# Final layer norm tail: vector-only normalisation with half-row stores from the sync queue, and a pivoted one-matmul row statistic for the last expert's rows

A Trainium2 kernel in Tile, reviewed for correctness before it was run.

## The reference

~~~python
import jax, jax.numpy as jnp
from jax import lax
import numpy as np
D_MODEL = 2048
BATCH = 1
SEQ = 256
DEPTH = 1
PLE_DIM = 256
R_HEADS = 16
R_HEAD = 64
R_WIDTH = R_HEADS * R_HEAD
DECAY_LORA = 64
AAA_LORA = 64
GATE_LORA = 160
R_GN_EPS = 64e-5
RWKV_COLS = 3 * R_WIDTH + DECAY_LORA + AAA_LORA + GATE_LORA
M_HEADS = 8
M_QK = 64
M_V = 128
M_WIDTH = M_HEADS * M_V
CONV_K = 4
CHUNK = 128
M_NORM_EPS = 1e-6
MLSTM_COLS = 2 * M_HEADS * M_QK + 2 * M_WIDTH + 2 * M_HEADS
GATE_COLS = 2 * D_MODEL
IN_COLS = RWKV_COLS + MLSTM_COLS + GATE_COLS
N_GROUPS = 4
EXPERTS_PER_GROUP = 8
N_EXPERTS = N_GROUPS * EXPERTS_PER_GROUP
TOP_K = 2
D_EXPERT = 512
MOE_BLOCK = 128
LN_EPS = 1e-5
ALPHA = (2 * DEPTH) ** 0.25
BETA = (8 * DEPTH) ** -0.25
kernel_name = 'hybrid_rwkv7_mlstm_hmoe_block'
F32 = jnp.float32
def _split(t, sizes):
    return jnp.split(t, np.cumsum(sizes)[:-1].tolist(), axis=-1)
def _layer_norm(x, w, b):
    xf = x.astype(F32)
    mu = xf.mean(-1, keepdims=True)
    var = jnp.square(xf - mu).mean(-1, keepdims=True)
    return ((xf - mu) * lax.rsqrt(var + LN_EPS) * w + b).astype(x.dtype)
def _head_norm(y, eps):
    mu = y.mean(-1, keepdims=True)
    var = jnp.square(y - mu).mean(-1, keepdims=True)
    return (y - mu) * lax.rsqrt(var + eps)
def _causal_conv(t, w, b):
    seq = t.shape[1]
    tp = jnp.pad(t, ((0, 0), (CONV_K - 1, 0), (0, 0)))
    return b + sum(w[j] * tp[:, j:j + seq] for j in range(CONV_K))
def _rwkv7_scan(r, decay, k, v, kk, a):
    bsz, _, h, n = r.shape
    def step(state, inp):
        r_t, w_t, k_t, v_t, kk_t, a_t = inp
        s_kk = jnp.einsum('bhvk,bhk->bhv', state, kk_t)
        state = (state * w_t[:, :, None, :]
                 - s_kk[..., None] * (kk_t * a_t)[:, :, None, :]
                 + v_t[..., None] * k_t[:, :, None, :])
        return state, jnp.einsum('bhvk,bhk->bhv', state, r_t)
    xs = tuple(jnp.moveaxis(t, 1, 0) for t in (r, decay, k, v, kk, a))
    _, ys = lax.scan(step, jnp.zeros((bsz, h, n, n), F32), xs)
    return jnp.moveaxis(ys, 0, 1)
def _rwkv7_mixer(z, mu, w0, w_w2, a0, w_a2, w_g2, k_k, k_a, r_k, lnx_w, lnx_b):
    bsz, seq, _ = z.shape
    z_prev = jnp.pad(z, ((0, 0), (1, 0), (0, 0)))[:, :-1]
    z = z + mu * (z_prev - z)
    r, k, v, zw, za, zg = _split(z, [R_WIDTH, R_WIDTH, R_WIDTH, DECAY_LORA, AAA_LORA, GATE_LORA])
    w = -jax.nn.softplus(-(w0 + jnp.tanh(zw) @ w_w2).astype(F32)) - 0.5
    decay = jnp.exp(-jnp.exp(w))
    a = jax.nn.sigmoid((a0 + za @ w_a2).astype(F32))
    g = jax.nn.sigmoid(zg) @ w_g2
    heads = lambda t: t.astype(F32).reshape(bsz, seq, R_HEADS, R_HEAD)
    r, k, v, decay, a = heads(r), heads(k), heads(v), heads(decay), heads(a)
    kk = k * k_k.astype(F32).reshape(R_HEADS, R_HEAD)
    kk = kk / jnp.maximum(jnp.sqrt(jnp.sum(kk * kk, -1, keepdims=True)), 1e-12)
    k = k * (1.0 + (a - 1.0) * k_a.astype(F32).reshape(R_HEADS, R_HEAD))
    y = _rwkv7_scan(r, decay, k, v, kk, a)
    y = _head_norm(y, R_GN_EPS).reshape(bsz, seq, R_WIDTH) * lnx_w + lnx_b
    bonus = (jnp.sum(r * k * r_k.astype(F32), -1, keepdims=True) * v).reshape(bsz, seq, R_WIDTH)
    return ((y + bonus) * g).astype(z.dtype)
def _mlstm_chunkwise(q, k, v, i_pre, log_f):
    bsz, h, seq, dqk = q.shape
    dv = v.shape[-1]
    nc = seq // CHUNK
    def chunks(t):
        return jnp.moveaxis(t.reshape(t.shape[:2] + (nc, CHUNK) + t.shape[3:]), 2, 0)
    causal = jnp.tril(jnp.ones((CHUNK, CHUNK), bool))
    def step(carry, inp):
        c_st, n_st, m_st = carry
        q_c, k_c, v_c, i_c, f_c = inp
        a = jnp.cumsum(f_c, -1)
        a_tot = a[..., -1]
        d = jnp.where(causal, a[..., :, None] - a[..., None, :] + i_c[..., None, :], -jnp.inf)
        inter = a + m_st[..., None]
        m_t = jnp.maximum(inter, d.max(-1))
        s = jnp.einsum('bhtd,bhsd->bhts', q_c, k_c) * jnp.exp(d - m_t[..., None])
        ie = jnp.exp(inter - m_t)
        num = (ie[..., None] * jnp.einsum('bhtd,bhde->bhte', q_c, c_st)
               + jnp.einsum('bhts,bhse->bhte', s, v_c))
        den = ie * jnp.einsum('bhtd,bhd->bht', q_c, n_st) + s.sum(-1)
        h_c = num / jnp.maximum(jnp.abs(den), jnp.exp(-m_t))[..., None]
        gl = a_tot[..., None] - a + i_c
        m_new = jnp.maximum(a_tot + m_st, gl.max(-1))
        sc = jnp.exp(a_tot + m_st - m_new)
        ge = jnp.exp(gl - m_new[..., None])
        c_st = sc[..., None, None] * c_st + jnp.einsum('bhs,bhsd,bhse->bhde', ge, k_c, v_c)
        n_st = sc[..., None] * n_st + jnp.einsum('bhs,bhsd->bhd', ge, k_c)
        return (c_st, n_st, m_new), h_c
    init = (jnp.zeros((bsz, h, dqk, dv), F32), jnp.zeros((bsz, h, dqk), F32),
            jnp.full((bsz, h), -jnp.inf, F32))
    _, hs = lax.scan(step, init, tuple(chunks(t) for t in (q, k, v, i_pre, log_f)))
    return jnp.moveaxis(hs, 0, 2).reshape(bsz, h, seq, dv)
def _mlstm_mixer(z, conv_w, conv_b, i_bias, f_bias, mh_w):
    bsz, seq, _ = z.shape
    qk, v, ig, fg, o = _split(z, [2 * M_HEADS * M_QK, M_WIDTH, M_HEADS, M_HEADS, M_WIDTH])
    qk = jax.nn.silu(_causal_conv(qk, conv_w, conv_b))
    q, k = _split(qk, [M_HEADS * M_QK, M_HEADS * M_QK])
    heads = lambda t, d: t.astype(F32).reshape(bsz, seq, M_HEADS, d).transpose(0, 2, 1, 3)
    q, k, v = heads(q, M_QK), heads(k, M_QK) * M_QK ** -0.5, heads(v, M_V)
    i_pre = (ig + i_bias).astype(F32).transpose(0, 2, 1)
    log_f = jax.nn.log_sigmoid((fg + f_bias).astype(F32)).transpose(0, 2, 1)
    h = _mlstm_chunkwise(q, k, v, i_pre, log_f)
    h = _head_norm(h, M_NORM_EPS).transpose(0, 2, 1, 3).reshape(bsz, seq, M_WIDTH) * mh_w
    return (jax.nn.sigmoid(o) * h).astype(z.dtype)
def _hier_moe(xf, w_rg, b_rg, w_re, b_re, w_gate, w_up, w_down):
    n, d = xf.shape
    lg = (xf @ w_rg).astype(F32) + b_rg
    g_sel = jnp.argmax(lg, -1)
    g_w = jnp.take_along_axis(jax.nn.softmax(lg, -1), g_sel[:, None], -1)
    le = ((xf @ w_re).astype(F32) + b_re).reshape(n, N_GROUPS, EXPERTS_PER_GROUP)
    le = jnp.take_along_axis(le, g_sel[:, None, None], 1)[:, 0]
    top_l, top_i = lax.top_k(le, TOP_K)
    wts = jax.nn.softmax(top_l, -1) * g_w
    eid = (g_sel[:, None] * EXPERTS_PER_GROUP + top_i).reshape(-1)
    tok = jnp.repeat(jnp.arange(n, dtype=jnp.int32), TOP_K)
    wt = wts.reshape(-1)
    order = jnp.argsort(eid)
    eid_s, tok_s, wt_s = eid[order], tok[order], wt[order]
    counts = jnp.bincount(eid, length=N_EXPERTS)
    start = jnp.cumsum(counts) - counts
    padded = ((counts + MOE_BLOCK - 1) // MOE_BLOCK) * MOE_BLOCK
    pend = jnp.cumsum(padded)
    pstart = pend - padded
    n_rows = TOP_K * n
    dest = pstart[eid_s] + (jnp.arange(n_rows) - start[eid_s])
    nb = -(-n_rows // MOE_BLOCK) + N_EXPERTS
    rows = nb * MOE_BLOCK
    tok_rows = jnp.zeros((rows,), jnp.int32).at[dest].set(tok_s)
    wt_rows = jnp.zeros((rows,), F32).at[dest].set(wt_s)
    blk_e = jnp.minimum(jnp.searchsorted(pend, jnp.arange(nb) * MOE_BLOCK, side='right'),
                        N_EXPERTS - 1)
    def one_block(args):
        t_idx, e = args
        xb = xf[t_idx]
        hb = jax.nn.silu(xb @ w_gate[e]) * (xb @ w_up[e])
        return hb @ w_down[e]
    out = lax.map(one_block, (tok_rows.reshape(nb, MOE_BLOCK), blk_e)).reshape(rows, d)
    out = out * wt_rows[:, None].astype(out.dtype)
    return jnp.zeros_like(xf).at[tok_rows].add(out)
def setup_inputs(seed: int = 0) -> dict:
    key = jax.random.key(seed)
    ks = iter(jax.random.split(key, 40))
    nrm = lambda shape, s: s * jax.random.normal(next(ks), shape, F32)
    uni = lambda shape, lo, hi: jax.random.uniform(next(ks), shape, F32, lo, hi)
    L, D = DEPTH, D_MODEL
    col_scale = jnp.concatenate([
        jnp.ones((2 * R_WIDTH,), F32), jnp.full((R_WIDTH,), BETA, F32),
        jnp.ones((RWKV_COLS - 3 * R_WIDTH + 2 * M_HEADS * M_QK,), F32),
        jnp.full((M_WIDTH,), BETA, F32),
        jnp.ones((2 * M_HEADS + M_WIDTH + GATE_COLS,), F32)])
    return {
        'x': nrm((BATCH, SEQ, D), 1.0),
        'p': nrm((L, BATCH, SEQ, PLE_DIM), 1.0),
        'w_in': nrm((L, D, IN_COLS), D ** -0.5) * col_scale,
        'mu_shift': uni((L, RWKV_COLS), 0.0, 1.0),
        'w0': uni((L, R_WIDTH), -6.0, -1.0),
        'w_w2': nrm((L, DECAY_LORA, R_WIDTH), 0.5 * DECAY_LORA ** -0.5),
        'a0': nrm((L, R_WIDTH), 0.1),
        'w_a2': nrm((L, AAA_LORA, R_WIDTH), 0.5 * AAA_LORA ** -0.5),
        'w_g2': nrm((L, GATE_LORA, R_WIDTH), GATE_LORA ** -0.5),
        'k_k': 0.85 + nrm((L, R_WIDTH), 0.05),
        'k_a': 1.0 + nrm((L, R_WIDTH), 0.05),
        'r_k': nrm((L, R_HEADS, R_HEAD), 0.1),
        'lnx_w': 1.0 + nrm((L, R_WIDTH), 0.05),
        'lnx_b': nrm((L, R_WIDTH), 0.01),
        'conv_w': nrm((L, CONV_K, 2 * M_HEADS * M_QK), CONV_K ** -0.5),
        'conv_b': nrm((L, 2 * M_HEADS * M_QK), 0.01),
        'i_bias': nrm((L, M_HEADS), 0.1),
        'f_bias': uni((L, M_HEADS), 3.0, 6.0),
        'mh_w': 1.0 + nrm((L, M_WIDTH), 0.05),
        'b_gate': nrm((L, GATE_COLS), 0.01),
        'w_br': nrm((L, R_WIDTH, D), BETA * R_WIDTH ** -0.5),
        'w_bm': nrm((L, M_WIDTH, D), BETA * M_WIDTH ** -0.5),
        'w_out': nrm((L, D, D), BETA * D ** -0.5),
        'ln1_w': 1.0 + nrm((L, D), 0.05),
        'ln1_b': nrm((L, D), 0.01),
        'w_rg': nrm((L, D, N_GROUPS), D ** -0.5),
        'b_rg': nrm((L, N_GROUPS), 0.01),
        'w_re': nrm((L, D, N_EXPERTS), D ** -0.5),
        'b_re': nrm((L, N_EXPERTS), 0.01),
        'w_gate': nrm((L, N_EXPERTS, D, D_EXPERT), BETA * D ** -0.5),
        'w_up': nrm((L, N_EXPERTS, D, D_EXPERT), BETA * D ** -0.5),
        'w_down': nrm((L, N_EXPERTS, D_EXPERT, D), BETA * D_EXPERT ** -0.5),
        'w_pg': nrm((L, D, D), D ** -0.5),
        'w_ple': nrm((L, PLE_DIM, D), BETA * PLE_DIM ** -0.5),
        'ln2_w': 1.0 + nrm((L, D), 0.05),
        'ln2_b': nrm((L, D), 0.01),
    }
def reference(x, p, w_in, mu_shift, w0, w_w2, a0, w_a2, w_g2, k_k, k_a, r_k, lnx_w, lnx_b,
              conv_w, conv_b, i_bias, f_bias, mh_w, b_gate, w_br, w_bm, w_out, ln1_w, ln1_b,
              w_rg, b_rg, w_re, b_re, w_gate, w_up, w_down, w_pg, w_ple, ln2_w, ln2_b):
    bsz, seq, d = x.shape
    for i in range(DEPTH):
        u = x @ w_in[i]
        u_r, u_m, u_g = _split(u, [RWKV_COLS, MLSTM_COLS, GATE_COLS])
        y_r = _rwkv7_mixer(u_r, mu_shift[i], w0[i], w_w2[i], a0[i], w_a2[i], w_g2[i],
                           k_k[i], k_a[i], r_k[i], lnx_w[i], lnx_b[i])
        y_m = _mlstm_mixer(u_m, conv_w[i], conv_b[i], i_bias[i], f_bias[i], mh_w[i])
        g_r, g_m = _split(u_g + b_gate[i], [d, d])
        mix = (jax.nn.sigmoid(g_r) * (y_r @ w_br[i])
               + jax.nn.sigmoid(g_m) * (y_m @ w_bm[i])) @ w_out[i]
        x = _layer_norm(ALPHA * x + mix, ln1_w[i], ln1_b[i])
        moe = _hier_moe(x.reshape(bsz * seq, d), w_rg[i], b_rg[i], w_re[i], b_re[i],
                        w_gate[i], w_up[i], w_down[i]).reshape(bsz, seq, d)
        ple = jax.nn.sigmoid(x @ w_pg[i]) * (p[i] @ w_ple[i])
        x = _layer_norm(ALPHA * x + moe + ple, ln2_w[i], ln2_b[i])
    return x
_drawn_inputs = setup_inputs
def setup_inputs(seed=0):
    import zlib
    import numpy as np
    out = dict(_drawn_inputs(seed))
    spreads = {}
    factors = {'w_w2': 8.0,
     'a0': 8.0,
     'w_a2': 3.299,
     'k_k': 40.226,
     'k_a': 8.0,
     'r_k': 5.023,
     'lnx_w': 8.0,
     'lnx_b': 64.0,
     'conv_b': 8.0,
     'i_bias': 64.0,
     'f_bias': 37.872,
     'mh_w': 8.0,
     'b_gate': 8.0,
     'ln1_b': 5.394,
     'b_rg': 64.0,
     'b_re': 64.0,
     'ln2_b': 5.816}
    for name, (base, spread) in spreads.items():
        noise = np.random.default_rng([zlib.crc32(name.encode()), seed]).standard_normal(out[name].shape)
        drawn = base * np.exp(spread * noise) if base else spread * noise
        out[name] = __import__('jax').numpy.asarray(drawn.astype(out[name].dtype))
    for name, factor in factors.items():
        out[name] = (out[name] * factor).astype(out[name].dtype)
    return out
~~~

## The kernel before

This version passed the check below.

Parts that the change does not touch are left out, as marked.

~~~python
import math
from collections import deque
from contextlib import ExitStack, nullcontext
import numpy as np
import concourse.bass as bass
import concourse.tile as tile
from concourse import mybir
from concourse._compat import with_exitstack
FT = mybir.dt.float32
FR = mybir.dt.float32r
I32 = mybir.dt.int32
AF = mybir.ActivationFunctionType
OP = mybir.AluOpType
AX = mybir.AxisListType
ENG = mybir.EngineType
D = 2048
T = 256
NE = 32
ALPHA = 2.0 ** 0.25
CDEC = math.exp(-0.5)
_VEC = {}
_n = 0
# ... lines 23 to 27 left out
NVEC = _n
_CST = {}
# ... lines 30 to 35 left out
NCST = _n
# ... lines 37 to 47 left out
    i = p % 64
    k = np.arange(64)[None, :]
    put("eye64", i == k)
    put("nm1", -1.0 * ((i % 2 == 0) & (k == i + 1)))
    put("m64", np.concatenate([i < k, i <= k], 1))
    put("lv", np.concatenate([((i // b) % 2 == 1) & (k // b == i // b - 1) for b in (2, 4, 8, 16, 32)], 1))
    put("eye32", p % 32 == np.arange(32)[None, :])
    put("io32", np.broadcast_to(np.arange(32) - 1.0e4, (128, 32)))
    put("row4", 4 * (p + 128 * np.arange(2)[None, :]) - 4096)
    put("tile", p // 32 + 4096)
    return c
def _selectors():
    s = np.zeros((128, 8, 128), np.float32)
    for h in range(8):
        s[h::64, h, :] = 1.0
    return s.reshape(128, 1024)
PG_AT = (3, 4, 5, 7, 8, 11, 12, 14, 15, 16)
RANK = [0, 1, 22, 25, 15, 16, 10, 9, 12, 5, 17, 11, 7, 8, 20, 19, 13, 3, 18, 14, 2, 26, 23, 6, 28, 4, 27, 21, 29, 24,
        30, 31]
N_32, N_64, N_96 = 17, 9, 7
NPG = 206
AHEAD, FAR = 4, 10
SPARE = 12
SPARE_0 = 6
LN2_POOL = (0, 2, 4, 6)
LAST_N = 5
FILL = {0: 38, 4: 38, 5: 36, 7: 40, 8: 57, 9: 36, 11: 48, 12: 82, 13: 20, 16: 57, 17: 36, 19: 3, 23: 57}
SPARE_L = 5
HOOK_W = (-4, 2, 8, 14, 20, 26)
Y_LV = (2, 2, 1, 1, 1, 1, 1, 1, 1, 1)
Y_BA = 3
Y_END = (2, 2, 2, 1, 1, 1, 1, 1, 1, 1, 3, 1, 1, 1, 1, 1, 1)
Y_PRO = (1, 1, 1, 2, 1, 1, 2, 2, 1, 1, 1, 1, 1, 2, 1, 2)
ORDER = (("m", 0, 0, 1, 2), ("m", 1, 2), ("g", 0), ("m", 1, 0, 1), ("g", 1, 2, 3, 4), ("m", 2, 2, 0, 1), ("g", 5, 6),
         ("m", 3, 2), ("m", 3, 0, 1), ("g", 7, 8, 9, 10, 11, 12, 13, 14, 15))
def _carve(t, off, *dims, p0=0, p1=128):
    n = int(np.prod(dims))
    ap = t[p0:p1, off:off + n]
    if len(dims) > 1:
        names = "abcde"[:len(dims)]
        ap = ap.rearrange("p (%s) -> p %s" % (" ".join(names), " ".join(names)),
                          **{m: d for m, d in zip(names, dims)})
    return ap
@with_exitstack
def hybrid_block(ctx: ExitStack, tc: tile.TileContext, xt, xp, vec, cst, sel8, rows, ln1c, pt, w_lora, w_rkv, w_qk,
                 w_mv, w_o, w_gt, lw, lg1, w_br, w_bm, w_out, ifb, w_rt, b_rt, w_gu0, w_gu2, w_dn, w_pg, out):
    nc = tc.nc
    pe, act, dve, pool, sp = nc.tensor, nc.scalar, nc.vector, nc.gpsimd, nc.sync
    mm = pe.matmul
    sb = ctx.enter_context(tc.tile_pool(name="sb", bufs=1))
    ps = ctx.enter_context(tc.tile_pool(name="ps", bufs=1, space=bass.MemoryType.PSUM))
    dr = ctx.enter_context(tc.tile_pool(name="dr", bufs=1, space=bass.MemoryType.DRAM))
    ctx.enter_context(tc.manual_schedule())
    rowsM = dr.tile([1, 2048], FT, name="rowsM")
    def bank2():
        return ps.tile([128, 2, 512], FT, name="dps", tag="d", bufs=2)
    def bank():
        return ps.tile([128, 512], FT, name="mps", tag="m", bufs=4)
    def big(i, dt=FT):
        return sb.tile([128, 4096], dt, name=f"B{i}", tag=f"B{i}")
    B = [big(i, FR if i in (2, 7, 8, 9, 11) else FT) for i in range(12)]
    M = sb.tile([128, 1024], FT, name="M")
    C = sb.tile([128, NCST - 128], FT, name="C")
    V = sb.tile([128, NVEC], FT, name="V")
    V1 = sb.tile([128, 35], FT, name="V1")
    sm = sb.tile([128, 160], FT, name="sm")
    def passing(dt=FT):
        return sb.tile([128, 1280], dt, name="R", tag="R")
# ... lines 116 to 127 left out
    xraw = _carve(B[3], 0, 16, 256)
    eps_r = sm[:, 0:1]
    eps_m = sm[:, 1:2]
    eps_l = sm[:, 2:3]
    one_c = sm[:, 3:4]
    dve.memset(eps_r, 64e-5)
    dve.memset(eps_m, 1e-6)
    dve.memset(eps_l, 1e-5)
    dve.memset(one_c, 1.0)
    lwt = _carve(M, 0, 512)
    lg1t = _carve(M, 512, 128)
# ... lines 139 to 144 left out
    def steps_of(u, srcs, ks):
        kind, _, ncol, _, _ = units[u]
        n = 2 if kind == "T" else 1
        for k in range(ks.start, ks.stop, 2 * n):
            loads.append((ncol, srcs[:, k:k + 2 * n, :]))
            subs.extend([(u, k, len(loads) - 1), (u, k + n, len(loads) - 1)])
    def unit(kind, srcs, nk, ncol, mv, evac):
        units.append((kind, nk, ncol, mv, evac))
        if srcs is not None:
            steps_of(len(units) - 1, srcs, range(nk))
    def load_x(a, b, q_):
        q_.dma_start(xraw[:, a:b], xt[:, a:b])
    def issue(n, q_=sp):
        while state["dma"] < min(n, len(loads)):
            i = state["dma"]
# ... lines 160 to 162 left out
            for o in range(0, src.shape[1], step_):
                n_ = slice(o, o + step_)
                q_.dma_start(dst[:, n_], src[:, n_])
                if not i and not o:
                    load_x(2, 4, sp)
            state["dma"] += 1
            if i in between:
# ... lines 170 to 176 left out
    def split(n, now):
        while state["split"] < min(n, len(subs)):
            i = state["split"]
            u, k, d = subs[i]
            open_ = [j for j in range(len(slots)) if used[j] < now and fits[j](u)]
            if not open_:
                assert i > now
                break
# ... lines 185 to 190 left out
            act.activation(h, src, AF.Copy)
            dve.tensor_tensor(l, src, h.bitcast(FT), op=OP.subtract)
            if second:
                issue(d + 5)
# ... lines 195 to 197 left out
    def empty(n=1, every=False):
        while n and evacs:
# ... lines 200 to 202 left out
            except StopIteration:
                evacs.pop(0)
        assert n or not evacs or not every
    def advance():
        empty()
        if not mixers:
            return
        if clock["wait"] > 0:
# ... lines 211 to 228 left out
    def run(hi):
        i = state["sub"]
        while i < len(subs) and subs[i][0] < hi:
            u, k, _ = subs[i]
            kind, nk, ncol, mv, evac = units[u]
            if i in at_step:
                at_step[i]()
# ... lines 236 to 239 left out
            h, l = slot_of.pop(i)
            while mv is of_y and free["y"] < k // 2:
                advance()
            first, last = k == 0, k + (2 if kind == "T" else 1) == nk
            if kind == "T":
                for k in (k, k + 1):
                    x, o = mv(k), (k % 2) * ncol
                    for c in range(ncol // 128):
                        w = slice(o + c * 128, o + c * 128 + 128)
                        mm(pt_[:, c], h[:, w], x.rearrange("p a t -> p (a t)"), start=k == 0, stop=False)
                        mm(pt_[:, c, :256], l[:, w], x[:, 0], start=False, stop=k == nk - 1)
            else:
                x = mv(k)
                mh, ml = x[:, 0], x[:, 1]
                def block(tb, mh=mh, ml=ml, h=h, l=l, first=first, last=last, o=pt_):
                    o, ts_ = o[:, tb, :], slice(tb * 128, tb * 128 + 128)
                    mm(o, mh[:, ts_], h, start=first, stop=False)
                    mm(o, ml[:, ts_], h, start=False, stop=False)
# ... lines 258 to 283 left out
    Q = _carve(F1, 1560, 4, 2, 64)
# ... lines 285 to 320 left out
    def shift_mix(dst, src, mu, omu):
        act.activation(dst, src, AF.Identity, bias=0.0, scale=omu)
        dve.scalar_tensor_tensor(dst[:, 1:], src[:, :255], mu, dst[:, 1:], op0=OP.mult, op1=OP.add)
    def shift_chunks(dst, src, mu, omu):
        s = src.rearrange("p (j n) -> p j n", n=64)
        act.activation(dst, s, AF.Identity, bias=0.0, scale=omu)
        dve.scalar_tensor_tensor(dst[:, :, 1:], s[:, :, :63], mu, dst[:, :, 1:], op0=OP.mult, op1=OP.add)
        dve.scalar_tensor_tensor(dst[:, 1:, :1], s[:, :3, 63:], mu, dst[:, 1:, :1], op0=OP.mult, op1=OP.add)
    def vm(name, i):
        return v_(name, i), V1[:, _VEC[name] + i:_VEC[name] + i + 1]
    def evac_lora(u):
        def f(p_):
# ... lines 333 to 367 left out
    def opening(g):
# ... lines 369 to 474 left out
        G = Gd[g % 2]
# ... lines 476 to 486 left out
    def closing(a, b):
        ends = [ending(g) for g in (a, b)]
        for k in range(11):
            X = bank(), bank()
            up, last = (sets[(k + i) % 2] for i in range(2))
            if k:
                for j in range(4):
                    for c, q in quads:
                        G = Gd[(k + 1) % 2][half[q], j, q, :] if c == q else Gx[(k + 1) % 2][half[q], j, :]
# ... lines 496 to 541 left out
    def ending(g):
# ... lines 543 to 545 left out
        P = (bank(), bank())
# ... lines 547 to 559 left out
        P = (bank(), bank())
# ... lines 561 to 587 left out
        P = (bank(), bank())
# ... lines 589 to 603 left out
        P = (bank(), bank())
# ... lines 605 to 990 left out
    wg_ = [None] * 12
    def place(i):
        if wg_[i] is None:
            wg_[i] = big(i)
        return wg_[i]
    QS = (2, 1, 0, 3)
# ... lines 997 to 1270 left out
    wts, rnk = (sb.tile([128, 2, 4, 8], FT, name=n) for n in ("wts", "rnk"))
# ... lines 1272 to 1295 left out
    cnt, most = sb.tile([1, 32], I32, name="cnt"), V[0:1, 129:130].bitcast(I32)
# ... lines 1297 to 1306 left out
    def expert_weights():
        act.activation(eg, eg, AF.Exp)
        dve.tensor_tensor(wt12, s2, s1, op=OP.subtract)
        dve.tensor_tensor(wt12, wt12, le, op=OP.mult)
        dve.tensor_reduce(ee, wt12, axis=AX.X, op=OP.add)
# ... lines 1312 to 1321 left out
        dve.tensor_tensor(wts, tall(wt12), wide(gsel), op=OP.mult)
    order = [sm[0:1, 14 + r:15 + r] if r < 18 else V1[0:1, 2 + r:3 + r] for r in range(NE)]
    key, kt, perm = (_carve(st, o, 32) for o in (0, 32, 96))
    kc, rc, cc = (st[:, 128 + i:129 + i] for i in range(3))
# ... lines 1326 to 1332 left out
    def ranks():
        dve.scalar_tensor_tensor(key, counts, 64.0, cst_("io32", 32), op0=OP.mult, op1=OP.subtract)
        dve.tensor_scalar(kt, counts, 0.0, None, op0=OP.is_equal)
        dve.scalar_tensor_tensor(kt, counts, 32.0, kt, op0=OP.is_gt, op1=OP.max)
# ... lines 1337 to 1348 left out
    def put_order():
# ... lines 1350 to 1352 left out
        dve.tensor_scalar(one[0:1], po[0:1, :32], 1.0e4, None, op0=OP.add)
        dve.tensor_copy(sm[0:1, 16:32].bitcast(I32), one[0:1, 2:18])
        dve.tensor_copy(V1[0:1, 20:34].bitcast(I32), one[0:1, 18:32])
        dve.tensor_copy(cnt, po[0:1, 32:64])
        step["sorted"] = True
# ... lines 1358 to 1371 left out
    SWT = _carve(B[11], 1792, 256)
    yq = _carve(B[11], 2048, 2048)
    OH = [_carve(M, 0, 2, 128), _carve(B[11], 1536, 2, 128)]
    hb = _carve(M, 768, 128)
    OHo = _carve(M, 896, 2, 32)
    pairs = _carve(M, 960, 2, 32)
    rsh = sm[:, 12:14]
    wsl, wsl2, wso = sm[:, 14:15], V1[:, 17:18], V1[:, 18:19]
    xgo = [_carve(C, _CST[n], 16, 32) for n in ("eye64", "tris")]
    OHn = _carve(C, _CST["tris"], 2, 32)
    hbo = [_carve(sm, 32, 128), _carve(V, 0, 128)]
    flat = lambda a: a.rearrange("p k s -> p (k s)")
    def hots(g):
# ... lines 1385 to 1395 left out
    def up_part(e, q, xs, pu):
        n = at.get(("gu", e, q))
        w = n if n is None else place(n)
        for k in range(4):
            for j in range(4):
# ... lines 1401 to 1404 left out
    def up_wide(e, q, xs, pu):
        w = _carve(place(at["gu", e, q]), 0, 4, 2, 512)
        for k in range(4):
            for h in range(2):
# ... lines 1409 to 1421 left out
    def glu(pu, dst, half=0.5):
        act.activation(dst, pu[:, :128], AF.Tanh, scale=0.5)
        dve.scalar_tensor_tensor(dst, dst, 1.0, pu[:, :128], op0=OP.add, op1=OP.mult)
        dve.scalar_tensor_tensor(dst, dst, half, pu[:, 128:256], op0=OP.mult, op1=OP.mult)
    def turn_h(h, ph=None):
        ph = bank() if ph is None else ph
        pe.transpose(ph[:, :128], h, ident)
        act.activation(h, ph[:, :128], AF.Copy)
        return h
    def down(e, hT_, pd=None, cs=range(4), on=False):
        pd = bank() if pd is None else pd
        for c in cs:
            w = _carve(place(at["dn", e, c // 2]), 0, 2, 2048)
            for j in range(4):
                mm(pd[32 * j:32 * j + 32, :], hT_[:, 32 * c:32 * c + 32], w[:, c % 2, 512 * j:512 * j + 512],
                   start=c == 0 and not on, stop=c == 3)
        return pd
    def weigh_group(g):
        for j, e in steps(g):
            dve.tensor_tensor(hots(g)[:, :, j], hots(g)[:, :, j],
                              column(wts, e)[:, :, None].to_broadcast([128, 2, 32]), op=OP.mult)
        pw = bank()
        for tb in range(2):
            pe.transpose(pw[:, tb * 128:tb * 128 + 128], OH[g % 2][:, tb, :], ident)
        act.activation(SWT, pw[:, :256], AF.Copy)
    def scatter(p0=0, p1=128, fresh=False):
        for j in range(4):
            o = slice(512 * j, 512 * j + 512)
            for tb in range(2):
                pz = bank()
# ... lines 1452 to 1462 left out
    def pick(oh, src=None, yo=None, pz=None, mid=None):
# ... lines 1464 to 1466 left out
        for tb in range(2):
            for j in range(4):
                mm(pz[32 * j:32 * j + 32, :], oh[:, tb, :], src[:, tb, 512 * j:512 * j + 512], start=tb == 0,
                   stop=tb == 1 and yo is not False)
        if mid:
            mid()
        if yo is not False:
            act.activation(yo, pz, AF.Copy)
        return yo
    def turned_to(dst, pz, i=slice(0, 4)):
        n = i.stop - i.start
        w, b = (lnc[:, m].rearrange("p (j i) -> p i j", i=4)[:, i, :, None].to_broadcast([128, n, 4, 32])
# ... lines 1479 to 1487 left out
    def first_rows(dst):
        oh, rk = hots(0)[:, :, 2], ranks()
        o = lambda i, j=0: slice(512 * j + 128 * i, 512 * j + 128 * i + 128)
        def picked(i):
            pz = bank()
# ... lines 1493 to 1496 left out
        def laid(i):
            pt_ = bank()
            pe.transpose(pt_[:, o(i)], yo_[:, o(i)], ident)
            turned_to(dst, pt_, slice(i, i + 1))
        next(rk)
        picked(QS[0])
# ... lines 1503 to 1517 left out
    def filling(e, pu):
        for i in range(FILL.get(e, 0)):
            mm(pu[:32, 384:385], cst_("ones", 32)[:32], cst_("ones", 1)[:32], start=True, stop=True)
    def hot_over(e, base, r, at=512):
        oh = _carve(r, at, 2, 128)
        hot(oh, e, base, 4)
        return oh.bitcast(FT)
    def turn_over(e, oh, ws, pw=None):
        pw = bank() if pw is None else pw
        for tb in range(2):
            pe.transpose(pw[:, tb * 128:tb * 128 + 128], oh[:, tb], ident)
        for tb in range(2):
            mm(pw[:, 256:257], oh[:, tb], column(wts, e)[:, tb:tb + 1], start=tb == 0, stop=tb == 1)
        dve.tensor_copy(ws, pw[:, 256:257])
        return pw
    def put_over(pw, r):
        act.activation(_carve(r, 1024, 256), pw[:, :256], AF.Copy)
    def weights_over(e, base, r):
        put_over(turn_over(e, hot_over(e, base, r), wsl), r)
    def split_over(pd, ws, yh, yl):
        act.activation(yh, pd, AF.Copy, scale=ws)
        dve.scalar_tensor_tensor(yl, pd, ws, yh.bitcast(FT), op0=OP.mult, op1=OP.subtract)
    def scatter_over(pd, r, zs, ws=wsl, *more):
        sets = [(_carve(r, 1024, 256), _carve(r, 0, 512), _carve(r, 512, 512)), *more]
        if pd is not None:
            split_over(pd, ws, *sets[0][1:])
        steps_ = [(o, y) for o, *ys in sets for y in ys]
        for tb in range(2):
            pz = [bank() if z is None else z for z in zs[4 * tb:4 * tb + 4]]
            for i, (oht, y) in enumerate(steps_):
                for j, z in enumerate(pz):
                    q = slice(32 * j, 32 * j + 32)
                    mm(z, oht[q, tb * 128:tb * 128 + 128], y[q], start=i == 0, stop=i == len(steps_) - 1)
            for j, z in enumerate(pz):
                o = slice(512 * j, 512 * j + 512)
                dve.tensor_tensor(acc[:, tb, o], acc[:, tb, o], z, op=OP.add)
    def rest(e, c, base, n, x):
        if base < T:
            with tc.If(c > base):
                gather_over(e, base, xgo[0])
                pu = bank()
                for q in QS:
                    at["gu", e, q] = n
                    load(("gu", e, q), n, x)
                    up_part(e, q, xgo[0], pu[:, :256])
                glu(pu, hbo[0])
                r, pd = passing(FR), bank2()[:, 0]
                turn_h(hbo[0])
                for q in range(2):
                    at["dn", e, q] = n
                    load(("dn", e, q), n, x)
                    down(e, hbo[0], pd, range(2 * q, 2 * q + 2))
                weights_over(e, base, r)
                scatter_over(pd, r, [None] * 8)
                rest(e, c, base + 32, n, x)
    def count(e, **kw):
        return nc.values_load(cnt[0:1, col(e):col(e) + 1], min_val=0, max_val=256,
                              skip_runtime_bounds_check_because="a count of 256 tokens", **kw)
    def which(e, eng=ENG.SP):
        return nc.values_load(order[RANK[e]].bitcast(I32), min_val=0, max_val=NE - 1, engines=(eng,),
                              skip_runtime_bounds_check_because="a number of an expert")
    lr = flat(xgo[0])
    lj = _carve(yq, 512, 2, 512)
    same = flat(xgo[1])[:, :128]
    statz = _carve(flat(xgo[1]), 128, 2, 4, 6)
    oh_l = OH[0]
    ar = _carve(M, 256, 512)
    wrow, idx = V1[:, 3:4], V1[:, 4:5].bitcast(I32)
    mvj, dj, sj, mrow, rrow, stj = V1[:, 5:7], V1[:, 7:8], V1[:, 8:9], V1[:, 9:10], V1[:, 10:11], V1[:, 11:17]
    def last_ready():
        pool.memset(lr, 0.0)
        for j in range(4):
            pool.dma_start(lr[32 * j:32 * j + 2], rows[:, 512 * j:512 * j + 512])
        dve.tensor_copy(same.rearrange("p (j n) -> p j n", j=4),
                        cst_("eye32", 32)[:, None, :].to_broadcast([128, 4, 32]))
    def spread_rows(ln2):
        r = passing(FR)
        rh, rl, sel = _carve(r, 0, 512), _carve(r, 512, 512), _carve(r, 1024, 2, 128)
        act.activation(rh, lr, AF.Copy)
        dve.tensor_tensor(rl, lr, rh.bitcast(FT), op=OP.subtract)
        dve.tensor_copy(sel, cst_("eye32", 2)[:, :, None].to_broadcast([128, 2, 128]))
        for j in range(4):
            n = slice(32 * j, 32 * j + 2)
            for i in range(2):
                pz = bank()
                mm(pz, sel[n, i, :], rh[n], start=True, stop=False)
                mm(pz, sel[n, i, :], rl[n], start=False, stop=True)
                act.activation(ln2[:, i, 512 * j:512 * j + 512], pz, AF.Copy)
    s1z, s2z, piv, dz = (_carve(M, o, n) for o, n in ((256, 4), (260, 4), (264, 1), (265, 1)))
    def last_scatter(junk):
        for j in range(4):
            o = slice(512 * j, 512 * j + 512)
            for tb in (1, 0):
                pz, z = bank(), acc[:, tb, o]
# ... lines 1612 to 1615 left out
                else:
                    act.activation(junk[:, o], z, AF.Copy, accum_out=s1z[:, j:j + 1])
                    if j == 0:
                        act.activation(piv, s1z[:, :1], AF.Copy, scale=-1.0 / 512)
                    act.activation(junk[:, o], z, AF.Square, bias=piv, accum_out=s2z[:, j:j + 1])
    def sums_to_mv():
        m_, v_2 = mv[:, 1, 0:1], mv[:, 1, 1:2]
        dve.tensor_reduce(m_, s1z, axis=AX.X, op=OP.add)
        dve.tensor_reduce(v_2, s2z, axis=AX.X, op=OP.add)
        dve.scalar_tensor_tensor(dz, m_, 1.0 / D, piv, op0=OP.mult, op1=OP.add)
        dve.scalar_tensor_tensor(dz, dz, -1.0, dz, op0=OP.mult, op1=OP.mult)
        dve.scalar_tensor_tensor(v_2, v_2, 1.0 / D, dz, op0=OP.mult, op1=OP.add)
        dve.tensor_scalar(m_, m_, 1.0 / D, None, op0=OP.mult)
    def norm_all(ln2, ob, summed=False):
        for tb in range(2):
            if not summed:
                for u in range(4):
                    dve.bn_stats(statz[:, tb, u], acc[:, tb, 512 * u:512 * u + 512])
            if summed and tb:
                sums_to_mv()
            else:
                dve.bn_aggr(mv[:, tb], statz[:, tb])
            act.activation(mv[:, tb, 1:2], mv[:, tb, 1:2], AF.Sqrt, bias=eps_l)
        act.activation(sm[:, 15:16], one_c, AF.Tanh)
        for tb in range(2):
            dve.reciprocal(mv[:, tb, 1:2], mv[:, tb, 1:2])
        yield
        for tb in range(2):
            for u in range(4):
                o = slice(512 * u, 512 * u + 512)
                a, z = acc[:, tb, o], ob[:, tb, o]
                dve.scalar_tensor_tensor(z, a, mv[:, tb, 0:1], ln2[:, 0, o], op0=OP.subtract, op1=OP.mult)
                if 4 * tb + u in LN2_POOL:
                    act.activation(z, z, AF.Copy, scale=mv[:, tb, 1:2])
                    pool.tensor_tensor(z, z, ln2[:, 1, o], op=OP.add)
                else:
                    dve.scalar_tensor_tensor(z, z, mv[:, tb, 1:2], ln2[:, 1, o], op0=OP.mult, op1=OP.add)
                if u == 3 and not summed:
                    sp.dma_start(out[tb * 128:tb * 128 + 128, :], ob[:, tb])
                yield
    def rows_ready():
        pw = bank()
        for tb in range(2):
            mm(pw[:, :1], oh_l[:, tb, :], column(wts, NE - 1)[:, tb:tb + 1], start=tb == 0, stop=tb == 1)
        for tb in range(2):
            mm(pw[:, 1:2], oh_l[:, tb, :], cst_("row4", 1, tb), start=tb == 0, stop=tb == 1)
        dve.tensor_scalar(wrow, pw[:, :1], 0.5, None, op0=OP.mult)
        dve.tensor_tensor(idx, pw[:, 1:2], cst_("tile", 1), op=OP.add)
    def rows_out(pd):
        z = _carve(passing(), 0, 512)
        dve.bn_stats(stj, pd)
        dve.bn_aggr(mvj, stj)
        pz = bank()
        mm(pz[:, :1], same, mvj[:, :1], start=True, stop=True)
        dve.scalar_tensor_tensor(dj, pz[:, :1], -0.25, mvj[:, :1], op0=OP.mult, op1=OP.add)
        dve.scalar_tensor_tensor(sj, dj, dj, mvj[:, 1:2], op0=OP.mult, op1=OP.add)
        mm(pz[:, 1:2], same, sj, start=True, stop=True)
        dve.tensor_scalar(mrow, pz[:, :1], 0.25, None, op0=OP.mult)
        act.activation(rrow, pz[:, 1:2], AF.Sqrt, scale=0.25, bias=eps_l)
        dve.scalar_tensor_tensor(z, pd, mrow, lj[:, 0], op0=OP.subtract, op1=OP.mult)
        dve.reciprocal(rrow, rrow)
        dve.scalar_tensor_tensor(z, z, rrow, lj[:, 1], op0=OP.mult, op1=OP.add)
        pool.indirect_dma_start(out=out.rearrange("t (j n) -> (t j) n", j=4),
                                out_offset=bass.IndirectOffsetOnAxis(ap=idx, axis=0), in_=z, in_offset=None,
                                bounds_check=4 * T - 1, oob_is_err=False)
    def next_over(e):
        hot(OHo, e, 32, 1)
    def rare(places, c):
        e = NE - 2
        oh = _carve(flat(xgo[1]), 176, 2, 128)
        with tc.If(c > 0, label="rare"):
            x = which(e, ENG.Pool)
            keys = [("gu", e, q) for q in QS] + [("dn", e, q) for q in range(2)]
            at.update({key: places[t % 2] for t, key in enumerate(keys)})
            hot(oh, e, 0, 4)
            turn(pick(oh[:, :, :32]), xgo[0])
            pu = bank()
            for q in QS:
                load(("gu", e, q), at["gu", e, q], x, pool)
                up_part(e, q, xgo[0], pu[:, :256])
            glu(pu, hbo[0])
            turn_h(hbo[0])
            dve.tensor_tensor(oh, oh, column(wts, e)[:, :, None].to_broadcast([128, 2, 128]), op=OP.mult)
            pw, pd = bank(), bank2()[:, 0]
            for tb in range(2):
                pe.transpose(pw[:, tb * 128:tb * 128 + 128], oh[:, tb, :], ident)
            act.activation(SWT, pw[:, :256], AF.Copy)
            for q in range(2):
                load(("dn", e, q), at["dn", e, q], x, pool)
                down(e, hbo[0], pd, range(2 * q, 2 * q + 2))
            act.activation(ar, pd, AF.Copy)
            for tb in range(2):
                for j in range(4):
                    q, o, pz = slice(32 * j, 32 * j + 32), slice(512 * j, 512 * j + 512), bank()
                    mm(pz, SWT[q, tb * 128:tb * 128 + 128], ar[q], start=True, stop=True)
                    dve.tensor_tensor(acc[:, tb, o], acc[:, tb, o], pz, op=OP.add)
            for key in keys:
                del at[key]
    rows_0 = first_rows(xg[0])
    ln2 = None
    CE = (ENG.PE, ENG.Activation, ENG.DVE)
    for e in range(NE - 2):
        g, i = (e + 2) // 4, (e + 2) % 4
        over, more = e > 1 and RANK[e] < N_32, e > 1 and RANK[e] < N_64
        nxt = e + 1 if e < NE - 3 else NE - 1
        pu = bank2()
        pu0, pu1 = (pu[:, n] for n in range(2))
        up = up_wide if e else lambda e, q, xs, p_: up_part(e, q, xs, p_[:, :256])
        def own_done(pz=None):
            parted(pu0, yo_)
            first(nxt, pz, lambda: folded(pu0, yo_, hb))
        if over:
            pu2 = bank2()
            pz = pu2[:, 1]
            r = passing(FR)
            back = [("gu", e, q) for q in QS]
            if i == 3 and nxt < NE - 1:
                hot_quad(g + 1)
            own = lambda q: up(e, q, xg[e % 2], pu0)
# ... lines 1735 to 1776 left out
        else:
# ... lines 1778 to 1788 left out
            if e == 0:
                glu(pu0, hb)
                sort()
            if i == 3 and nxt < NE - 1:
                hot_quad(g + 1)
            if e == 0:
                turn_h(hb)
                pd = down(e, hb)
                first(nxt)
            else:
                own_done()
            release(*(("gu", e, q) for q in (QS if e else QS[:3])))
        if e == NE - 5:
            late = idle.popleft(), idle.popleft()
        if e == 2:
            x_at = idle.popleft()
            x1T.append(_carve(place(x_at), 0, 16, 256))
            acc = _carve(place(idle.popleft()), 0, 2, 2048)
        if e == 0:
            release(("dn", e, 0), ("dn", e, 1))
            pool.memset(pairs, 0.0)
            for n in range(0, 128, 32):
                pool.tensor_copy(pairs[n:n + 32, n // 64], cst_("eye32", 32)[n:n + 32])
        fetch()
        over_next = 1 < nxt < NE - 1 and RANK[nxt] < N_32
        if over_next:
            cn = count(nxt, engines=CE + (ENG.SP,))
            tc.mark_branch_hint_location(f"up{nxt}", cn > 32, engines=(ENG.PE,))
        if e == NE - 6:
            cr = count(NE - 2, engines=CE + (ENG.Pool,))
            tc.mark_branch_hint_location("rare", cr > 0, engines=(ENG.PE,))
        turn(yo_, xg[(e + 1) % 2])
        if over_next:
            next_over(nxt)
        if i == 0:
            scatter(64 if g == 1 else 0, fresh=g == 1)
        if e == 3:
            turn_all()
        if e in PG_AT:
            ple(PG_AT.index(e))
        if e == NE - 6:
            hot(oh_l, NE - 1, 0, 4)
        if e == NE - 5:
            rare(late, cr)
            last_ready()
        if e == NE - 4:
            ln2, ob = (_carve(place(n), 0, 2, 2048) for n in late)
            rows_ready()
            spread_rows(ln2)
        if nxt == NE - 1:
            weigh_group(g)
        if e:
            pd = down(e, hb)
        for j in range(4):
            act.activation(yq[32 * i:32 * i + 32, 512 * j:512 * j + 512], pd[32 * j:32 * j + 32, :], AF.Copy)
        if i == 3 and nxt < NE - 1:
            weigh_group(g)
        done = [("dn", e, 0), ("dn", e, 1)]
        if over:
            with tc.If(c > 32) as few:
                zs = [pu[:, 0], pu[:, 1]] + [None] * 6
                if more:
                    y2, oht2 = flat(xgo[0]), yo_[:, :256]
                    oh2 = _carve(flat(xgo[1]), 0, 2, 128)
                    hot(oh2, e, 64, 4)
                    pd = down(e, hbo[0])
                    split_over(pd, wso, _carve(r, 0, 512), _carve(r, 512, 512))
                    with tc.If(c < 65) as one_set:
                        refill(done)
                        scatter_over(None, r, zs, wso)
                    with one_set.Else():
                        turn_over(e, oh2, wsl2, pu2[:, 1])
                        down(e, hbo[1], pu2[:, 0])
                        refill(done)
                        act.activation(oht2, pu2[:, 1, :256], AF.Copy)
                        act.activation(y2, pu2[:, 0], AF.Copy, scale=wsl2)
# ... lines 1865 to 1868 left out
                    scatter_over(pd, r, zs, wso)
            with few.Else():
                refill(done, True)
        elif e:
            release(*done)
            fetch()
        if over_next:
            c = cn
    last_scatter(ob[:, 1])
    e = NE - 1
    for j in range(4):
        pool.tensor_copy(lj[32 * j:32 * j + 32], ln2[32 * j:32 * j + 32, :, 512 * j:512 * j + 512])
    na = norm_all(ln2, ob, True)
    pul, pd = bank2()[:, 0, :256], bank()
    up_part(e, QS[0], xg[0], pul)
    next(na)
    for q in QS[1:]:
        up_part(e, q, xg[0], pul)
    for _ in range(LAST_N):
        next(na)
    pick(oh_l[:, :, :32], acc, False, pd)
    glu(pul, hb, wrow)
    act.activation(sm[:, 15:16], one_c, AF.Sqrt)
    warm = bank()
    for i in range(2 * SPARE_L):
        if i == SPARE_L:
            turn_h(hb)
        mm(warm[:, :128], ident, cst_("ones"), start=True, stop=True)
    load_most = lambda **kw: nc.values_load(most, min_val=0, max_val=320,
                                            skip_runtime_bounds_check_because="a count of 256 tokens, or 64 more", **kw)
    tc.mark_branch_hint_location("far", load_most(engines=(ENG.PE,)) > 96, engines=(ENG.PE,))
    list(na)
    act.activation(dz, _carve(place(at["dn", e, 1]), 0, 1), AF.Copy)
    for tb in range(2):
        act.dma_start(out[tb * 128:tb * 128 + 128, :], ob[:, tb])
    down(e, hb, pd, on=True)
    rows_out(pd)
    with tc.If(load_most() > 96, label="far"):
        for e in range(NE):
            if RANK[e] < N_96:
                rest(e, count(e, engines=CE + (ENG.SP,)), 96 if e > 1 else 32, idle[0], which(e) if e > 1 else None)
        list(norm_all(ln2, ob))
        act.activation(sm[:, 15:16], one_c, AF.Sqrt)
        pd = bank()
        pick(oh_l[:, :, :32], acc, False, pd)
        rows_out(down(NE - 1, hb, pd, on=True))
def _layout(i):
    f = lambda n: np.asarray(i[n])[0]
    A = np.ascontiguousarray
    perm = (16 * np.arange(128)[None, :] + np.arange(16)[:, None]).reshape(-1)
    kp = lambda w, n: A(w.reshape(n, 128, w.shape[1]).transpose(1, 0, 2))
    tiles = lambda w, c: A(np.stack([kp(w[:, o:o + c], w.shape[0] // 128) for o in range(0, w.shape[1], c)]))
    x, p, w_in = np.asarray(i["x"])[0], f("p"), f("w_in")
    a = {}
    a["xt"] = kp(x.T, 16)
    a["xp"] = A(x[:, perm])
    cols = {"mu_l": np.zeros(384, np.float32)}
    mu = f("mu_shift")
    cols["mu_r"], cols["mu_k"], cols["mu_v"] = mu[:1024], mu[1024:2048], mu[2048:3072]
    cols["mu_l"][:288] = mu[3072:]
    cols["mu_l"][320:352] = cols["mu_l"][256:288]
    for n in ("w0", "a0", "k_k", "k_a", "lnx_w", "lnx_b", "conv_b", "mh_w", "b_gate"):
        cols[n] = f(n)
    cols["r_k"] = f("r_k").reshape(-1)
    for j in range(4):
        cols["cw%d" % j] = f("conv_w")[j]
    vec = np.zeros((128, NVEC), np.float32)
    for n, v in cols.items():
        vec[:, _VEC[n]:_VEC[n] + v.size // 128] = v.reshape(-1, 128).T
    a["vec"] = vec
# ... lines 1939 to 1965 left out
    a["b_rt"] = A(np.concatenate([f("b_rg"), f("b_re")])[None])
    gu = np.stack([f(n).reshape(NE, 128, 4, 4, 512).transpose(0, 1, 3, 2, 4) for n in ("w_gate", "w_up")], 4)
    gu = gu.transpose(0, 2, 1, 3, 4, 5).reshape(NE, 4, 128, 4096)
    gu[0, 3] = gu[0, 3].reshape(128, 4, 2, 4, 128).transpose(0, 1, 3, 2, 4).reshape(128, 4096)
    a["w_gate"], a["w_up"] = A(gu[:, :2]), A(gu[:, 2:])
    a["w_down"] = A(f("w_down").reshape(NE, 2, 2, 128, D).transpose(0, 1, 3, 2, 4).reshape(NE, 2, 128, 4096))
    n = -(-D // NPG)
    wpg, wpl = np.zeros((128, 16, n * NPG), np.float32), np.zeros((128, 2, n * NPG), np.float32)
# ... lines 1974 to 1977 left out
_INS = ["xt", "xp", "vec", "cst", "sel8", "rows", "ln1c", "pt", "w_lora", "w_rkv", "w_qk", "w_mv", "w_o", "w_gt", "lw",
        "lg1", "w_br", "w_bm", "w_out", "ifb", "w_rt", "b_rt", "w_gate", "w_up", "w_down", "w_pg"]
_OUTS = [((256, 2048), "float32")]
def kernel(**inputs):
# ... lines 1982 to 1989 left out
    for name in _INS:
        a = laid[name]
        arrays[f"in_{name}_dram"] = a
        args.append(nc.dram_tensor(f"in_{name}_dram", a.shape, _mybir.dt.from_np(a.dtype), kind="ExternalInput").ap())
    for i, (shape, dtype) in enumerate(_OUTS):
        dt = _mybir.dt.from_np(_np.dtype(dtype))
        args.append(nc.dram_tensor(f"out_{i}_dram", shape, dt, kind="ExternalOutput").ap())
# ... lines 1997 to 2002 left out
~~~

## The change

The change shortens the end of the kernel. The second layer norm now normalises wholly on the Vector engine and sends each half row block to `out` from the sync queue as soon as it is ready, in place of a Vector, Scalar and Pool split with two late stores from the Scalar queue. For the last expert's rows, the already known token means are gathered by one-hot as a pivot. The sums of the deviations and of the squares then come from one two-column matmul instead of two dependent matmuls. A Sqrt table load and the transpose of `hb` also move earlier.

~~~diff
--- before.py
+++ after.py
@@ -68,10 +68,9 @@
 NPG = 206
 AHEAD, FAR = 4, 10
 SPARE = 12
 SPARE_0 = 6
-LN2_POOL = (0, 2, 4, 6)
-LAST_N = 5
+LAST_N = 2
 FILL = {0: 38, 4: 38, 5: 36, 7: 40, 8: 57, 9: 36, 11: 48, 12: 82, 13: 20, 16: 57, 17: 36, 19: 3, 23: 57}
 SPARE_L = 5
 HOOK_W = (-4, 2, 8, 14, 20, 26)
 Y_LV = (2, 2, 1, 1, 1, 1, 1, 1, 1, 1)
@@ -1583,8 +1582,9 @@
     oh_l = OH[0]
     ar = _carve(M, 256, 512)
     wrow, idx = V1[:, 3:4], V1[:, 4:5].bitcast(I32)
     mvj, dj, sj, mrow, rrow, stj = V1[:, 5:7], V1[:, 7:8], V1[:, 8:9], V1[:, 9:10], V1[:, 10:11], V1[:, 11:17]
+    dsj, prow, nrow = V1[:, 7:9], V1[:, 17:18], V1[:, 18:19]
     def last_ready():
         pool.memset(lr, 0.0)
         for j in range(4):
             pool.dma_start(lr[32 * j:32 * j + 2], rows[:, 512 * j:512 * j + 512])
@@ -1644,15 +1644,12 @@
             for u in range(4):
                 o = slice(512 * u, 512 * u + 512)
                 a, z = acc[:, tb, o], ob[:, tb, o]
                 dve.scalar_tensor_tensor(z, a, mv[:, tb, 0:1], ln2[:, 0, o], op0=OP.subtract, op1=OP.mult)
-                if 4 * tb + u in LN2_POOL:
-                    act.activation(z, z, AF.Copy, scale=mv[:, tb, 1:2])
-                    pool.tensor_tensor(z, z, ln2[:, 1, o], op=OP.add)
-                else:
-                    dve.scalar_tensor_tensor(z, z, mv[:, tb, 1:2], ln2[:, 1, o], op0=OP.mult, op1=OP.add)
-                if u == 3 and not summed:
-                    sp.dma_start(out[tb * 128:tb * 128 + 128, :], ob[:, tb])
+                dve.scalar_tensor_tensor(z, z, mv[:, tb, 1:2], ln2[:, 1, o], op0=OP.mult, op1=OP.add)
+                if u % 2:
+                    o = slice(512 * u - 512, 512 * u + 512)
+                    sp.dma_start(out[tb * 128:tb * 128 + 128, o], ob[:, tb, o])
                 yield
     def rows_ready():
         pw = bank()
         for tb in range(2):
@@ -1660,19 +1657,25 @@
         for tb in range(2):
             mm(pw[:, 1:2], oh_l[:, tb, :], cst_("row4", 1, tb), start=tb == 0, stop=tb == 1)
         dve.tensor_scalar(wrow, pw[:, :1], 0.5, None, op0=OP.mult)
         dve.tensor_tensor(idx, pw[:, 1:2], cst_("tile", 1), op=OP.add)
+    def row_pivot():
+        pw = bank()
+        for tb in range(2):
+            mm(pw[:, :1], oh_l[:, tb, :], mv[:, tb, 0:1], start=tb == 0, stop=tb == 1)
+        act.activation(prow, pw[:, :1], AF.Copy)
     def rows_out(pd):
         z = _carve(passing(), 0, 512)
         dve.bn_stats(stj, pd)
         dve.bn_aggr(mvj, stj)
+        dve.tensor_tensor(dj, mvj[:, :1], prow, op=OP.subtract)
+        dve.scalar_tensor_tensor(sj, dj, dj, mvj[:, 1:2], op0=OP.mult, op1=OP.add)
         pz = bank()
-        mm(pz[:, :1], same, mvj[:, :1], start=True, stop=True)
-        dve.scalar_tensor_tensor(dj, pz[:, :1], -0.25, mvj[:, :1], op0=OP.mult, op1=OP.add)
-        dve.scalar_tensor_tensor(sj, dj, dj, mvj[:, 1:2], op0=OP.mult, op1=OP.add)
-        mm(pz[:, 1:2], same, sj, start=True, stop=True)
-        dve.tensor_scalar(mrow, pz[:, :1], 0.25, None, op0=OP.mult)
-        act.activation(rrow, pz[:, 1:2], AF.Sqrt, scale=0.25, bias=eps_l)
+        mm(pz[:, :2], same, dsj, start=True, stop=True)
+        dve.scalar_tensor_tensor(mrow, pz[:, :1], 0.25, prow, op0=OP.mult, op1=OP.add)
+        act.activation(nrow, pz[:, :1], AF.Square, scale=0.25)
+        act.activation(nrow, nrow, AF.Identity, scale=-1.0, bias=eps_l)
+        act.activation(rrow, pz[:, 1:2], AF.Sqrt, scale=0.25, bias=nrow)
         dve.scalar_tensor_tensor(z, pd, mrow, lj[:, 0], op0=OP.subtract, op1=OP.mult)
         dve.reciprocal(rrow, rrow)
         dve.scalar_tensor_tensor(z, z, rrow, lj[:, 1], op0=OP.mult, op1=OP.add)
         pool.indirect_dma_start(out=out.rearrange("t (j n) -> (t j) n", j=4),
@@ -1836,8 +1839,10 @@
             rows_ready()
             spread_rows(ln2)
         if nxt == NE - 1:
             weigh_group(g)
+        if nxt == NE - 1:
+            act.activation(sm[:, 15:16], one_c, AF.Sqrt)
         if e:
             pd = down(e, hb)
         for j in range(4):
             act.activation(yq[32 * i:32 * i + 32, 512 * j:512 * j + 512], pd[32 * j:32 * j + 32, :], AF.Copy)
@@ -1889,19 +1894,16 @@
     pick(oh_l[:, :, :32], acc, False, pd)
     glu(pul, hb, wrow)
     act.activation(sm[:, 15:16], one_c, AF.Sqrt)
     warm = bank()
+    turn_h(hb)
+    row_pivot()
     for i in range(2 * SPARE_L):
-        if i == SPARE_L:
-            turn_h(hb)
         mm(warm[:, :128], ident, cst_("ones"), start=True, stop=True)
     load_most = lambda **kw: nc.values_load(most, min_val=0, max_val=320,
                                             skip_runtime_bounds_check_because="a count of 256 tokens, or 64 more", **kw)
     tc.mark_branch_hint_location("far", load_most(engines=(ENG.PE,)) > 96, engines=(ENG.PE,))
     list(na)
-    act.activation(dz, _carve(place(at["dn", e, 1]), 0, 1), AF.Copy)
-    for tb in range(2):
-        act.dma_start(out[tb * 128:tb * 128 + 128, :], ob[:, tb])
     down(e, hb, pd, on=True)
     rows_out(pd)
     with tc.If(load_most() > 96, label="far"):
         for e in range(NE):
@@ -1910,8 +1912,9 @@
         list(norm_all(ln2, ob))
         act.activation(sm[:, 15:16], one_c, AF.Sqrt)
         pd = bank()
         pick(oh_l[:, :, :32], acc, False, pd)
+        row_pivot()
         rows_out(down(NE - 1, hb, pd, on=True))
 def _layout(i):
     f = lambda n: np.asarray(i[n])[0]
     A = np.ascontiguousarray
~~~

## The check

The check is the build for the chip, then a run in the instruction-level simulator with its race detector on. The run must end, and the outputs must be finite and agree with the reference within bounds. The ways it can end:

A. it passes
B. a data race: two accesses to the same memory (SBUF, PSUM or DRAM) that nothing orders, a PSUM bank conflict among them
C. a semaphore race: a wait that different increments can meet, or an increment or clear that is not ordered with a wait and can change what the wait sees
D. deadlock or hang: instructions wait on each other for ever, whether the build finds the cycle, the simulator stops, or the run times out
E. NaN or inf turns up in an output or on the way
F. wrong values: finite, but they differ from the reference by more than the check allows
G. a read of memory that was never written or still holds another tile's data, or an access out of bounds
H. the build refuses the kernel: no space, an operand or instruction that the hardware rules do not allow, or a check of the builder such as low-precision accumulation
I. the chip stops the program with an error

## The review, before the run

**Overlapping writes to `out` (most exposed).** Four `sp.dma_start(out[..., o], ob[:, tb, o])` now precede `pool.indirect_dma_start`, which overwrites some of the same rows.
- The old code had the same overlap from the ACT queue, and from the SP queue in the "far" branch. It passed with the race detector, so accesses to `out` are tracked.
- The half-row patterns still intersect the scatter's full view of `out`, so the scatter waits for all four.
- At u=1 the store covers columns 0..1024 and at u=3 columns 1024..2048. Each follows the four `scalar_tensor_tensor` writes of its own range.
- In the far branch, the rewrite of `ob` and the second stores meet the same write-after-read and write-after-write cases as before.

**Removed ACT read of the last `dn` tile.** It only delayed the ACT stores until the weights had landed. `down` has its own dependency on that tile, and nothing uses that value of `dz`.

**PSUM slots, tag "m", 4 buffers.** The first writes now come in the order `pd`, `ph` (in `turn_h`), `pw` (in `row_pivot`), `warm`, `pz`.
- That is five tiles with `pd` live throughout, against four before. Strict rotation would hand `pz` the slot of `pd`, which is read after `pz`, and that would deadlock.
- Slots come from a free pool. `ph` and `pw` each end with an ACT copy and `warm` with its tenth matmul, so three slots are free for `pz`.
- In the far branch, after the second `norm_all`, only `pd`, `pw` and `pz` are needed.

**Engine order.** PE runs pick, transpose, pivot, warm matmuls, then `down`. The transpose needs `glu`, which DVE reaches after two norm steps. ACT's copies wait only for PE, and SP's stores wait for DVE. There is no cycle. The generator has nine yields: one `next`, two by `LAST_N`, and the rest by `list(na)`.

**Scratch columns.** `dsj = V1[:, 7:9]` is exactly `dj` and `sj`, and both are written on all 128 partitions before the matmul.
- `prow` and `nrow` reuse columns 17 and 18 (`wsl2`, `wso`), whose last users are the overflow experts of the main loop.
- `rest` uses `wsl`, and the far path calls `row_pivot` again anyway.
- `order` occupies V1 columns 20..33, so nothing collides.
- `sm[:, 15:16]` was already scratch, because `put_order` fills only 16..31.

**`row_pivot` operands.** `mv[:, tb, 0:1]` holds the mean from before the first yield. The later Sqrt and reciprocal touch only column 1. `oh_l` is M[0:256], clear of `s1z` (256..) and `hb` (768..), and it was already read here by `pick`. Its four copies of the 32 slots give the pivot on partition 32j+r, matching `pd`.

**Algebra.** With d_j = mean_j − p, the mean is p + 0.25·Σd_j. The variance is 0.25·Σ(var_j + d_j²) − (0.25·Σd_j)².
- `mrow` is the first expression.
- `nrow` is −(0.25·Σd)² + eps. Used as the Sqrt bias with scale 0.25 on column 1, it gives the variance plus eps.
- The pivot omits only the last expert's contribution, so the subtracted square should be small and cancellation mild.
- An empty slot has pivot 0, data 0 and sqrt(eps), so no NaN. Its index falls out of bounds and is dropped.

**PSUM reads by two engines.** DVE (`mrow`) and ACT (`nrow`, `rrow`) both read `pz`, and the old code had the same pair. Same-bank accesses by two engines within one tile are serialised. Each DVE instruction takes only one PSUM tensor.

**Legality.** The new matmuls are fp32 by fp32 with one or two columns. The ACT biases are [128,1] SBUF columns. Square and Identity are used elsewhere in the kernel.

**Least trust:** the overlapping DRAM stores against the indirect scatter, then the fifth bank while `pd` is held.

Chances: A 0.89, B 0.03, C 0.01, D 0.02, E 0.01, F 0.02, G 0.01, H 0.01, I 0.00.

Forecast: A.

## The result

The version passed the check. It also gave the right result on a Trainium2 chip.

## Which parts matter

Each of these was run through the same check:

- the change without its part at lines 1668 to 1840 (from `pz = bank()`) of the kernel before: passed the check

## Why

The pass shows no failure to explain. What follows says what holds at the exposed places. The partial run left out the one-matmul statistic and the early Sqrt load (lines 1668 to 1840) and kept the rest; it passed too. The vector-only norm and the half-row stores therefore hold with the two-matmul statistic as well, and the full version shows that the new statistic is also sound.

**Stores and scatter into `out`.** `norm_all` issues a store at u = 1 for columns 0 to 1023 and at u = 3 for columns 1024 to 2047, in both row blocks. The slice `slice(512 * u - 512, 512 * u + 512)` covers both quarters just written, so every column of `out` is stored. `list(na)` stands before `rows_out(pd)`, so all four stores come ahead of `pool.indirect_dma_start` in code order. The two overlap in memory, and Tile's tracking of accesses orders them. Keeping the one-quarter slice for the store would have left half of the columns of `out` without a store, so that the scatter alone wrote there. Moving `list(na)` below `rows_out(pd)` would have let norms without the last expert land over the scattered rows. Neither slip was run.

**PSUM slots.** Tag "m" has four slots. After `pick` writes `pd`, the first writes come in the order `ph`, `pw`, `warm`, `pz`. `turn_h` and `row_pivot` each end their tile with a copy on ACT, and `warm` ends with its tenth matmul. `pd` lives on until `dve.scalar_tensor_tensor(z, pd, mrow, ...)`. That read waits for `mrow`, which is computed from `pz`. If `pz` had to take the slot of `pd`, it would wait for a reader that itself waits for `pz`. The build finished, so `pz` got one of the other three slots.

**Algebra.** `same` sums each value over the four 32-partition blocks. With d_j = mean_j − p, column 0 of `pz` is Σd_j and column 1 is Σ(var_j + d_j²). `mrow` is p + 0.25·Σd_j. `nrow` is eps − (0.25·Σd_j)², and the Sqrt with scale 0.25 and bias `nrow` takes the root of the variance plus eps. The identity holds for any p that is the same on all four blocks of a row, as the four copies in `oh_l` make it, provided the same `prow` is subtracted in `dj` and added back in `mrow`. A good p only keeps the subtracted square small. A pivot left from before the far branch would leave the algebra right and cost some rounding (not run). Dropping the minus sign in `scale=-1.0` would add the square instead of subtracting it (not run).

**The pivot in SBUF.** `act.activation(prow, pw[:, :1], AF.Copy)` takes the pivot out of PSUM. `mrow` reads `pz` and `prow` as two tensors. The Trainium skill, page "PSUM — Partial Sum Buffer", says that with two PSUM tensor inputs the Vector engine reads the second as zeros and reports no error. Using `pw` there directly would have given that instruction two PSUM tensor inputs (not run).

**Scratch.** `dsj = V1[:, 7:9]` is exactly `dj` and `sj` side by side, so a single matmul reads both. `prow` and `nrow` take over `wsl2` and `wso`. Their last use is in the overflow code of the main loop; `rest` uses `wsl`.

**Not settled.** Nothing shown says whether the far branch ran, so its second `row_pivot`, its rewrite of `ob` and its second set of stores rest on reading. No timing is shown, so the gain in speed is open.

## On a chip

A simulator pass leaves open how DMAs that overlap in memory behave on silicon: the Trainium skill, page "DMA: Bandwidth & Descriptors", says that only the full completion semaphore shows that the data has landed, so the scatter into `out` depends on that wait. The version also gave the right result on a Trainium2 chip. Whether that run took the far branch is not shown.

## The review in hindsight

The forecast was right. The deciding steps were placing all four stores before the scatter and writing out the variance with the pivot. For the slots, it listed the first writes in order and saw that strict rotation would hand `pz` the slot of `pd`, which is a place where a deadlock could have come from.

That last point was closed with "Slots come from a free pool", a statement about the allocator and not a line of the kernel. The finished build agrees with it: `pz` did not have to wait for the slot of `pd`.

On the numbers, "The pivot omits only the last expert's contribution" argues for small cancellation. The stronger point was available from the code: any `prow` that is equal on the four blocks of a row gives the exact mean and variance in algebra, so a poor pivot does harm through rounding, which grows with its distance from the mean and could in the extreme spoil the root.

## What to carry to other kernels

When a change adds a short-lived PSUM tile next to a long-lived one, list the first writes under that tag, mark which tiles have had their last access (read or write), and check that the newest need not wait for a tile whose own later read or write depends on it. When a mean and variance are rewritten around a pivot, check that the same pivot is used for all parts of a row, subtracted and added back, that it lies near the mean, and that the square of the mean deviation is subtracted. Copy the pivot to SBUF before it meets another PSUM tensor in one Vector instruction. When whole stores become partial ones, check that their slices cover every column and that any scatter that must win comes after all of them in the code and waits for their completion.
